# A change to a kernel

A Trainium2 kernel in raw Bass. Each change is traced through the code before it is run; then its result is given, and at the end why.

## The inputs

From the reference program:

~~~python
D_MODEL = 1024
BATCH = 1
SEQ = 512
DEPTH = 1
DEC_BATCH = 8
DEC_SEQ = 8
PAST_LEN = 512
PAGE_SIZE = 128
NSA_HEADS = 8
NSA_KV_HEADS = 2
NSA_GROUP = NSA_HEADS // NSA_KV_HEADS
HEAD_DIM = 64
CMP_LEN = 32
CMP_STRIDE = 16
CMP_HIDDEN = 4 * HEAD_DIM
SEL_BLOCK = 64
SEL_TOP = 16
WINDOW = 512
WIN_Q_BLOCK = 128
SEL_Q_BLOCK = 64
DN_HEADS = 8
DN_HEAD_DIM = 64
CONV_W = 4
DN_CHUNK = 64
NUM_BUCKETS = 32
MAX_DISTANCE = 128
N_GROUPS = 4
EXPERTS_PER_GROUP = 8
N_EXPERTS = N_GROUPS * EXPERTS_PER_GROUP
TOP_K_IN_GROUP = 2
D_EXPERT = D_MODEL // 4
EPS = 1e-6
NEG_INF = -1e30
F32 = jnp.float32
NSA_Q_DIM = NSA_HEADS * HEAD_DIM
NSA_KV_DIM = NSA_KV_HEADS * HEAD_DIM
DN_DIM = DN_HEADS * DN_HEAD_DIM
DN_CONV_DIM = 3 * DN_DIM
MIX_WIDTH = NSA_Q_DIM + DN_DIM
IN_SPLITS = (NSA_Q_DIM, NSA_KV_DIM, NSA_KV_DIM, NSA_KV_DIM, NSA_KV_DIM, NSA_KV_DIM, NSA_KV_DIM,
             3 * NSA_HEADS, DN_CONV_DIM, DN_HEADS, DN_HEADS, DN_DIM)
IN_DIM = sum(IN_SPLITS)
~~~

The reference program's inputs, by name, type and shape:

~~~text
x_prompt: float32 [1, 512, 1024]
x_sample: float32 [8, 8, 1024]
cache_cmp_k: float32 [1, 40, 128, 2, 64]
cache_cmp_v: float32 [1, 40, 128, 2, 64]
cache_sel_k: float32 [1, 40, 128, 2, 64]
cache_sel_v: float32 [1, 40, 128, 2, 64]
cache_win_k: float32 [1, 8, 512, 2, 64]
cache_win_v: float32 [1, 8, 512, 2, 64]
state_delta: float32 [1, 8, 8, 64, 64]
state_conv: float32 [1, 8, 3, 1536]
page_table: int32 [8, 4]
c_prompt: float32 [1, 1024]
c_sample: float32 [8, 1024]
rel_bias: float32 [32, 8]
w_ada: float32 [1, 1024, 6144]
b_ada: float32 [1, 6144]
norm_mix_g: float32 [1, 1024]
norm_ffn_g: float32 [1, 1024]
w_in: float32 [1, 1024, 3368]
cmp_pos_k: float32 [1, 32, 64]
cmp_w1_k: float32 [1, 2048, 256]
cmp_w2_k: float32 [1, 256, 64]
cmp_pos_v: float32 [1, 32, 64]
cmp_w1_v: float32 [1, 2048, 256]
cmp_w2_v: float32 [1, 256, 64]
conv_w: float32 [1, 4, 1536]
dn_a_log: float32 [1, 8]
dn_dt_bias: float32 [1, 8]
dn_norm_g: float32 [1, 64]
w_out: float32 [1, 1024, 1024]
router_group_w: float32 [1, 1024, 4]
router_group_b: float32 [1, 4]
router_expert_w: float32 [1, 1024, 32]
router_expert_b: float32 [1, 32]
expert_w_gate: float32 [1, 32, 1024, 256]
expert_w_up: float32 [1, 32, 1024, 256]
expert_w_down: float32 [1, 32, 256, 1024]
final_norm_g: float32 [1024]
~~~

## The kernel

This version passes the check below. Parts that the changes do not touch are left out, as marked.

~~~python
from contextlib import ExitStack
import math
import numpy as np
import concourse.bass as bass
from concourse import mybir
F32 = mybir.dt.float32
I32 = mybir.dt.int32
ALU = mybir.AluOpType
ACT = mybir.ActivationFunctionType
AX = mybir.AxisListType.X
P = 128
D = 1024
# ... lines 13 to 15 left out
TS = 8
NTOK = SEQ + NB * TS
TILES = 5
PT = SEQ // P
# ... lines 20 to 27 left out
HD = 64
# ... lines 29 to 33 left out
BUCKETS = 32
MAXDIST = 128
DNH = 8
CONVD = 3 * DNH * HD
CW = 4
NE = 32
# ... lines 40 to 57 left out
def bucket_edges():
    half = BUCKETS // 2
    edges, last = [], -1
# ... lines 61 to 70 left out
        self.eng, self.sem, self.n = eng, sem, 0
# ... lines 72 to 83 left out
def stage_front(nc, m, sb, sem, t, outs):
    PS = m.PS
# ... lines 86 to 112 left out
    before = lambda n, e: sum(o == e for o in own[:n + 1])
# ... lines 114 to 118 left out
    with ExitStack() as ctx:
        def tb(name, shape):
            return ctx.enter_context(nc.sbuf_tensor(name, shape, F32))
# ... lines 122 to 147 left out
        raw = [m.raw[:, s].rearrange("p (j n) -> p j n", n=P) for s in range(2)]
        block = ctx.enter_context(nc.Block())
        def evacuate(eng, n, copy, done):
# ... lines 151 to 153 left out
            if chan:
                if g == QG:
                    copy(m.qT[:, i, :].rearrange("p (b n) -> p b n", b=2), PS[:, b:b + 2, 0:HALF]).then_inc(done, 1)
                else:
# ... lines 158 to 160 left out
                    copy(m.xc[:, ch, CW - 1 + SEQ:].rearrange("p (b j) -> p b j", j=TS + CW - 1)[:, :, CW - 1:],
                         PS[:, b + 1, SEQ - HALF:HALF].rearrange("p (b j) -> p b j", j=TS)).then_inc(done, 1)
            else:
# ... lines 164 to 166 left out
                if i == PT:
                    copy(dst[:, 0:w // 2], PS[0:r, b, 0:w // 2])
                    copy(dst[:, w // 2:], PS[r:2 * r, b, 0:w // 2]).then_inc(done, 1)
# ... lines 170 to 173 left out
                copy(dst, src).then_inc(done, 1)
        BANK = [0, 1, 2, 3, 4, 1, 3, 5]
        @block.sync
        def _(sp):
# ... lines 178 to 202 left out
            sp.dma_start(m.pt[:, :], t["page_table"].rearrange("b p -> (b p)").unsqueeze(0)).then_inc(pt_in, 16)
# ... lines 204 to 233 left out
        def _(pool):
            link = Chain(pool, pchain)
            link(nc.gpsimd.memset(m.ident[:], 0.0))
            nc.gpsimd.affine_select(out=m.ident[:], in_=m.ident[:], compare_op=ALU.not_equal, fill=1.0, base=0,
                                    pattern=[[-1, P]], channel_multiplier=1).then_inc(ident_ok, 1)
# ... lines 239 to 242 left out
            link(nc.gpsimd.affine_select(out=m.before[:], in_=m.ones[:], compare_op=ALU.is_gt, fill=0.0, base=0,
                                         pattern=[[1, P]], channel_multiplier=-1))
            link(nc.gpsimd.affine_select(out=m.seen[:], in_=m.ones[:, 0:1], compare_op=ALU.is_ge, fill=0.0, base=1 - CMP_LEN,
                                         pattern=[[0, 1]], channel_multiplier=1))
            link = Chain(pool, masks)
            for i, c in enumerate((HD, TS)):
                nb = P // c
                u = m.same[:, i, :].rearrange("p (b j) -> p b j", j=c)
                link(nc.gpsimd.memset(m.same[:, i, :], 1.0))
                link(nc.gpsimd.affine_select(out=u, in_=u, compare_op=ALU.is_ge, fill=0.0, base=0,
                                             pattern=[[-c, nb], [0, c]], channel_multiplier=1))
                link(nc.gpsimd.affine_select(out=u, in_=u, compare_op=ALU.is_ge, fill=0.0, base=c - 1,
                                             pattern=[[c, nb], [0, c]], channel_multiplier=-1))
                link(nc.gpsimd.affine_select(out=m.upinc[:, i, :], in_=m.same[:, i, :], compare_op=ALU.is_ge,
                                             fill=0.0, base=0, pattern=[[1, P]], channel_multiplier=-1))
                link(nc.gpsimd.tensor_scalar(upneg[:, i, :], m.upinc[:, i, :], 1.0, 1e30, ALU.subtract, ALU.mult))
            for c in range(2):
                link(nc.gpsimd.tensor_copy(m.chunk[:, c, :].rearrange("p (a j) -> p a j", j=HD),
                                           m.same[:, 0, c * HD:(c + 1) * HD].unsqueeze(1).to_broadcast([P, 2, HD])))
            link(nc.gpsimd.tensor_copy(m.bmask[:, :], m.same[:, 1, 0:NB * TS:TS]))
            for l in range(6):
                w = 2 ** l
# ... lines 265 to 273 stand in the diff
                link(nc.gpsimd.tensor_copy(m.levelC[r], level[r, :, r]))
                link(nc.gpsimd.tensor_copy(m.upincC[r], m.upinc[r, :, r]))
                link(nc.gpsimd.tensor_copy(m.upnegC[r], upneg[r, :, r]))
                link(nc.gpsimd.tensor_copy(m.identC[r], m.ident[r, r]))
            pool.wait_ge(rb_ok, 2 * (BUCKETS + 1) + 1)
# ... lines 279 to 289 left out
        def _(act):
# ... lines 291 to 311 left out
            for j in range(2, 4):
                nc.scalar.copy(rowsA[:, j * 512:(j + 1) * 512], PS[strip(j), 6, :]).then_inc(row_a, 1)
# ... lines 314 to 327 left out
        def _(dve):
# ... lines 329 to 336 left out
            for v in range(2):
                bias(V.memset(rrow[:, v, :], NEG))
                for b in range(BUCKETS):
# ... lines 340 to 342 left out
                    V.tensor_copy(rrow[:, v, a:z], rbT[:, b:b + 1].to_broadcast([H, z - a])).then_inc(rb_ok, 1)
# ... lines 344 to 354 left out
            V.tensor_tensor(both, PS[:, 7, 128:128 + 2 * KD * NSEQ].rearrange("p (k s) -> p k s", s=NSEQ),
                            vecT[:, 0:2 * KD].unsqueeze(2).to_broadcast([P, 2 * KD, NSEQ]), ALU.add).then_inc(modT_ok, 1)
# ... lines 357 to 396 left out
        def _(pe):
# ... lines 398 to 404 left out
            nc.tensor.transpose(PS[:, 4, 0:3 * KD], vecs, m.ident[96:96 + 3 * KD, 96:96 + 3 * KD]).then_inc(v_ps, 1)
# ... lines 406 to 411 left out
            def turn(k):
                for i in range(PT):
                    last = nc.tensor.transpose(PS[:, BANK[k], i * P:(i + 1) * P], xt(i)[:, k * P:(k + 1) * P], m.ident[:, :])
                last.then_inc(xT_ps, 1)
# ... lines 416 to 492 left out
        nc.tensor.matmul(bank, lhs, rhs, start=True, stop=True)
def load_pages(nc, eng, first, last, m, pool_rows, dst, done):
    with nc.Fori(first, last, engines=[eng.engine]) as b:
# ... lines 496 to 500 left out
    with nc.Fori(first, last, engines=[eng.engine]) as b:
# ... lines 502 to 506 left out
def stage_middle(nc, m, sb, sem, t, outs):
    PS = m.PS
# ... lines 509 to 529 left out
    with ExitStack() as ctx:
        def tb(name, shape):
            return ctx.enter_context(nc.sbuf_tensor(name, shape, F32))
# ... lines 533 to 543 left out
        raw = [m.raw[:, s].rearrange("p (j n) -> p j n", n=P) for s in range(2)]
# ... lines 545 to 698 left out
        def _(dve):
# ... lines 700 to 760 left out
            V.tensor_tensor(m.gbm[:, :, :], m.bmask[:, :].unsqueeze(2).to_broadcast([P, NB, DNH]),
                            m.g[:, PT, :].unsqueeze(1).to_broadcast([P, NB, DNH]), ALU.mult).then_inc(mask_ok, 1)
            dve.wait_ge(y_ok, QK)
            for i in range(0, TILES, 2):
                dve.wait_ge(kv_ps, i + 1)
                V.tensor_copy(m.kvt[:, i, :], PS[:, 4 + 2 * (i % 2):6 + 2 * (i % 2), :].rearrange("p b n -> p (b n)")).then_inc(kv_v, 1)
# ... lines 767 to 770 left out
            V.tensor_tensor(m.cum[:, 2], m.cum[:, 1], m.cum[:, 0], ALU.subtract).then_inc(cum_ok, 1)
# ... lines 772 to 881 left out
                                  start=(c == 0), stop=(c == NHC - 1))
            last.then_inc(out_ps, 1)
def stage_delta(nc, m, sb, sem, t, outs):
    PS = m.PS
    ss_in = sem("ss_in")
# ... lines 887 to 893 stand in the diff
    zero_in, zeroed = sem("d_zero_in"), sem("d_zeroed")
    M4 = DNH // 2
    R = NB * TS
    C = HD
    W = DNH * C
# ... lines 899 to 919 stand in the diff
        mxf = m.mixT[:, 0:M4, :].rearrange("p c n -> p (c n)")
        vf, osq = mxf[:, 0:W], mxf[:, W:2 * W]
        zero = mxf[0:R, 2 * W:2 * W + D]
        S, Sd = tb("S", [P, M4, 2, HD]), tb("Sd", [P, M4, HD])
        oss = tb("oss", [P, TILES, 2, DNH])
        xcf = m.xc[:, :, :].rearrange("p c n -> p (c n)")
        vm = xcf[0:R, 0:NB * W].rearrange("p (b n) -> p b n", b=NB)
        gsp, bsp, gbc, egb = [xcf[:, x * W:(x + 1) * W] for x in range(4)]
        dm = xcf[:, 4 * W:6 * W].rearrange("p (s n) -> p s n", s=2)
# ... lines 929 to 935 left out
        r3 = lambda a: a.rearrange("p (h d) -> p h d", d=HD)
# ... lines 937 to 939 left out
        blk = lambda e, mm: slice(e * HW + mm * C, e * HW + (mm + 1) * C)
        head = lambda e, mm: slice((2 * mm + e) * HD, (2 * mm + e + 1) * HD)
        spread8 = lambda a: a.unsqueeze(1).to_broadcast([P, DNH, C])
        @block.sync
        def _(sp):
# ... lines 945 to 947 left out
            sp.wait_ge(zero_in, 1)
            sp.dma_start(m.h2_dram.ap()[NTOK:NTOK + NT, :], zero[0:NT]).then_inc(zeroed, 16)
            sp.wait_ge(s_ok, C2)
            for e in range(2):
                sp.dma_start(outs[8][0, 0].rearrange("(m e) k v -> e k m v", e=2)[e], S[half[e], :, e]).then_inc(sto, 16)
            sp.wait_ge(ss_ok, M4)
            for mm in range(M4):
                for e in range(2):
                    sp.dma_start(outs[16][0].rearrange("b (m e) k v -> e m k b v", e=2)[e, mm], Sn[half[e], mm]).then_inc(m.state_out, 16)
# ... lines 957 to 959 left out
        def _(pool):
            G_ = nc.gpsimd
            link = Chain(pool, pchain)
            def spreads(i):
                v = VAR[i]
                pool.wait_ge(a_ps, i)
                G_.tensor_tensor(r4(gsp), em(g[:, i, :]), over(m.upincC[:, v, :]), ALU.mult).then_inc(sp_ok, 1)
                G_.tensor_tensor(r4(bsp), em(beta[:, i, :]), over(m.identC[:, :]), ALU.mult).then_inc(sp_ok, 1)
                if i >= 2:
                    pool.wait_ge(qk_ok, i - 1)
                G_.tensor_tensor(r4(dm[:, i % 2, :]), em(cum[:, 0, i, :]), over(m.upnegC[:, v, :]), ALU.subtract).then_inc(cn_ok, 1)
                pool.wait_ge(b_ps, i)
                G_.tensor_copy(r3(gbc), bc(g[:, i, :])).then_inc(sp_ok, 1)
            def scaled(i):
# ... lines 974 to 976 left out
                G_.tensor_tensor(v3, v3, bc(beta[:, i, :]), ALU.mult).then_inc(kv_ok, 1)
            def queries(i):
                pool.wait_ge(egb_ok, i + 1)
                pool.wait_ge(c_ps, i + 1)
                q = m.yT[:, 0:M4, i * P:(i + 1) * P]
                last = G_.tensor_tensor(q, q, egb.rearrange("p (m n) -> p m n", n=P), ALU.mult)
                if i == PT:
                    link(last)
                    for mm in range(M4):
# ... lines 986 to 1006 stand in the diff
            queries(4)
            pool.wait_ge(ss_in, 32)
            for e in range(2):
                if e:
                    pool.wait_ge(sn_ok, 1)
                G_.tensor_tensor(Sn[half[e]], Ss[half[e]].rearrange("p b m v -> p m b v"),
                                 egls[half[e], :, e::2].rearrange("p b m -> p m b").unsqueeze(3).to_broadcast([HD, M4, NB, HD]), ALU.mult).then_inc(sn_ok, 1)
        @block.scalar
        def _(act):
            def pair_decay(i):
                act.wait_ge(d_in, i + 1)
                nc.scalar.activation(dm[:, i % 2, :], dm[:, i % 2, :], ACT.Exp).then_inc(d_exp, 1)
            def query_decay(i):
                act.wait_ge(b_ps, i + 1)
                if i:
# ... lines 1022 to 1031 stand in the diff
                nc.scalar.copy(o(i)[half[c], :], PS[half[1 - c], 6, :]).then_inc(o_ok, 1)
            def square(i):
                if i:
# ... lines 1035 to 1067 stand in the diff
            act.wait_ge(v_ok, C2 + 1)
# ... lines 1069 to 1078 stand in the diff
        def _(dve):
            link = Chain(dve, chain)
            V = nc.vector
            def pair_decay(i):
                dve.wait_ge(a_ps, i + 1)
                if i:
                    dve.wait_ge(cn_ok, i)
                V.tensor_tensor(dm[:, i % 2, :], PS[:, BANKS[i][0], :], dm[:, i % 2, :], ALU.subtract).then_inc(d_in, 1)
            def with_beta(i):
                dve.wait_ge(d_exp, i + 1)
                V.tensor_tensor(bt[:, i % 4, :], PS[:, BANKS[i][1], :], dm[:, i % 2, :], ALU.mult).then_inc(b1_ok, 1)
            def couplings(i):
                x = BANKS[i][3]
                two = lambda a: a.rearrange("p (e n) -> p e n", e=2)
                dve.wait_ge(c_ps, i + 1)
                dve.wait_ge(b1_ok, i + 1)
                V.tensor_tensor(two(bt[:, i % 4, :]), PS[:, x:x + 2, 0:HW], two(bt[:, i % 4, :]), ALU.mult).then_inc(bt_ok, 1)
                V.tensor_tensor(two(qk[:, i, :]), PS[:, x:x + 2, HW:W], two(dm[:, i % 2, :]), ALU.mult).then_inc(qk_ok, 1)
            def norm(i, part):
                if part == 0:
                    dve.wait_ge(o_sq, i + 1)
                    V.reduce_sum(oss[:, i, 0, :], r3(osq), AX).then_inc(o_ss, 1)
                else:
                    dve.wait_ge(o_rt, i + 1)
# ... lines 1103 to 1133 stand in the diff
                    dve.wait_ge(zero_ok, 1)
                else:
                    dve.wait_ge(s_ok, n)
                for e in range(2):
                    last = V.tensor_tensor(Sd[half[e]], S[half[e], :, e], egl[half[e], c, i, e::2].unsqueeze(2).to_broadcast([HD, M4, HD]), ALU.mult)
                link(last)
                dve.wait_ge(ws_ps, n + 1)
                dve.wait_ge(u_ok, i + 1)
                if n >= 2:
                    dve.wait_ge(so_ps, n - 1)
                V.tensor_tensor(vf[half[c], :], U[half[c], i % 2, :], PS[half[c], 7, :], ALU.subtract).then_inc(v_ok, 1)
            def new_state(n):
                dve.wait_ge(sk_ps, n + 1)
                for e in range(2):
                    last = V.tensor_tensor(S[half[e], :, e], Sd[half[e]], PS[half[e], 7, 0:HW].rearrange("p (m v) -> p m v", v=HD), ALU.add)
# ... lines 1149 to 1165 stand in the diff
                if x in CHUNK_AT:
# ... lines 1167 to 1189 stand in the diff
            r = slice(0, R)
            dve.wait_ge(so_ps, C2)
            dve.wait_ge(ws_ps, C2 + 1)
            dve.wait_ge(u_ok, PT + 1)
            V.tensor_tensor(vf[r, :].rearrange("p (m e v) -> p e m v", e=2, v=HD), U[r, PT % 2, :].rearrange("p (m e v) -> p e m v", e=2, v=HD),
                            PS[r, 4:6, 0:HW].rearrange("p e (m v) -> p e m v", v=HD), ALU.subtract).then_inc(v_ok, 1)
            dve.wait_ge(v_ok, C2 + 1)
            dve.wait_ge(qg_ok, TILES)
            V.tensor_tensor(vm[:, 0:NB // 2, :], vf[r, :].unsqueeze(1).to_broadcast([R, NB // 2, W]),
                            m.bmask[r, 0:NB // 2].unsqueeze(2).to_broadcast([R, NB // 2, W]), ALU.mult).then_inc(vm_v, 1)
# ... lines 1200 to 1208 left out
        def _(pe):
            MM = nc.tensor.matmul
            col = lambda mm: slice(mm * P, (mm + 1) * P)
            blocks = [(e, mm, c) for e in range(2) for mm in range(M4) for c in range(2)]
            def prep_a(i):
                if i == 2:
                    pe.wait_ge(egb_ok, 2)
                    pe.wait_ge(b1_ok, 2)
                elif i >= 3:
                    pe.wait_ge(qk_ok, i)
                if i:
                    pe.wait_ge(sp_ok, 3 * i - 1)
                MM(PS[:, BANKS[i][0], :], m.same[:, 0, :], gsp, start=True, stop=True)
                MM(PS[:, BANKS[i][1], :], m.same[:, 0, :], bsp, start=True, stop=True).then_inc(a_ps, 1)
            def prep_b(i):
                if i >= 2:
                    pe.wait_ge(d_in, i + 1)
                if i:
                    pe.wait_ge(sp_ok, 3 * i)
                for mm in range(M4):
                    last = MM(PS[:, BANKS[i][2], col(mm)], gbc[:, col(mm)], m.upinc[:, VAR[i], :], start=True, stop=True)
                last.then_inc(b_ps, 1)
            def prep_c(i):
                if i == 1:
                    pe.wait_ge(qk_ok, 1)
                elif i >= 2:
                    pe.wait_ge(egb_ok, i + 1)
                    pe.wait_ge(b1_ok, i + 1)
                x = BANKS[i][3]
                for e, mm, c in blocks:
                    tok = slice(i * P + c * C, i * P + (c + 1) * C)
                    kT, q = m.yT[half[e], M4 + mm, tok], m.yT[half[e], mm, tok]
                    MM(PS[half[c], x + e, mm * C:(mm + 1) * C], kT, kT, start=True, stop=True)
                    last = MM(PS[half[c], x + e, HW + mm * C:HW + (mm + 1) * C], kT, q, start=True, stop=True)
# ... lines 1243 to 1298 stand in the diff
                pe.wait_ge(w_ok, i + 1)
                if n:
                    pe.wait_ge(s_ok, n)
                else:
                    pe.wait_ge(qk_ok, PT + 1)
# ... lines 1304 to 1311 left out
            def to_state(n):
                i, c = n // 2, n % 2
                pe.wait_ge(v_ok, n + 1)
                for mm in range(M4):
                    for e in range(2):
                        last = MM(PS[half[e], 7, mm * HD:(mm + 1) * HD], kg[half[c], i, head(e, mm)], vf[half[c], head(e, mm)], start=True, stop=True)
                last.then_inc(sk_ps, 1)
                for e, mm, _ in blocks[::2]:
                    last = MM(PS[half[1 - c], 6, head(e, mm)], qk[half[c], i, blk(e, mm)], vf[half[c], head(e, mm)],
                              start=False, stop=True, skip_group_check=True)
                last.then_inc(so_ps, 1)
            prep_a(0)
            prep_c(0)
            prep_b(0)
# ... lines 1326 to 1365 stand in the diff
                        last = MM(PS[0:R, 4 + e, mm * HD:(mm + 1) * HD], wm[half[e], mm, b * R:(b + 1) * R], Ss[half[e], b, mm, :], start=(b == 0), stop=(b == NB - 1))
            last.then_inc(ws_ps, 1)
            pe.wait_ge(qg_ok, PT + 1)
            pe.wait_ge(o_ok, C2)
            pe.wait_ge(s_ok, C2)
            for mm in range(M4):
                for b in range(NB):
                    for e in range(2):
                        last = MM(PS[0:R, 6 + e, mm * HD:(mm + 1) * HD], qgm[half[e], mm, b * R:(b + 1) * R], Ss[half[e], b, mm, :],
# ... lines 1375 to 1381 left out
            pe.wait_ge(u_ok, PT + 1)
            pe.wait_ge(o_T, 3)
# ... lines 1384 to 1394 left out
def stage_attention(nc, m, sb, sem, t, outs):
    PS = m.PS
# ... lines 1397 to 1438 left out
    at = lambda p: pieces.index(p)
    last_of = lambda u: at(turn_pieces(u)[-1])
    with ExitStack() as ctx:
        def tb(name, shape):
            return ctx.enter_context(nc.sbuf_tensor(name, shape, F32))
# ... lines 1444 to 1519 left out
        def _(act):
# ... lines 1521 to 1535 left out
            def take_turned(u):
                kind, br, a, g = units[u]
                for piece in turn_pieces(u):
# ... lines 1539 to 1543 left out
                    if kind == "p":
                        k = KV * P * min(2, a + 1 - 2 * x)
                        nc.scalar.copy(pT(u)[:, x * 4 * P:x * 4 * P + k], b[:, 0:k]).then_inc(pt_a, 1)
# ... lines 1547 to 1669 left out
        def _(pe):
# ... lines 1671 to 1674 left out
            def keys(s):
                for piece in key_pieces(s):
# ... lines 1677 to 1681 left out
                    bank = PS[:, 4 + n % 2, :]
# ... lines 1683 to 1721 left out
            def turn(u):
                kind, br, a, g = units[u]
                pe.wait_ge(n_ok, u + 1)
                for piece in turn_pieces(u):
                    n, x = at(piece), piece[2]
                    free(n)
                    bank = PS[:, 4 + n % 2, :]
# ... lines 1729 to 1744 left out
            def values(u):
# ... lines 1746 to 1749 left out
                bank = PS[:, 6 + out_of(u) % 2, :]
# ... lines 1751 to 1789 left out
T = 64
# ... lines 1791 to 1793 left out
RING = 6
# ... lines 1795 to 1798 left out
ORDER = [x for e in range(NE) for x in [("over", o) for o in range(NOV) if BEFORE[o] == e] + [("base", e)]]
# ... lines 1800 to 1810 left out
    for half in range(2):
        cols = slice(half * 512, (half + 1) * 512)
        sp.dma_start(w_out_parts(m)[:, :, cols], t["w_out"][0].rearrange("(c p) n -> p c n", p=P)[:, :, cols]).then_inc(m.wo_in[half], 16)
def stage_moe(nc, m, sb, sem, t, outs):
    PS = m.PS
# ... lines 1816 to 1828 left out
    with ExitStack() as ctx:
        def tb(name, shape, dt=F32):
            return ctx.enter_context(nc.sbuf_tensor(name, shape, dt))
# ... lines 1832 to 1875 left out
        lm, C = tb("lm", [P, TILES, NE]), tb("C", [P, TILES, NE])
# ... lines 1877 to 1881 left out
        def _(sp):
            def load_base(n):
                e, done = ORDER[n][1], bw_in[n % RING]
# ... lines 1885 to 1903 left out
            for n in range(RING, NT):
# ... lines 1905 to 1908 left out
                else:
# ... lines 1910 to 1912 left out
                    done = bw_in[n % RING]
# ... lines 1914 to 1970 left out
        def _(pe):
# ... lines 1972 to 2024 left out
            def turn(n):
                if n >= 2:
                    pe.wait_ge(t_ok, n - 1)
                pe.wait_ge(r_in[n % XR], 16 * (n // XR + 1))
                for c in range(KD):
                    last = nc.tensor.transpose(PS[:, n % 2, c * T:(c + 1) * T], xr[:, n % XR, c * P:(c + 1) * P], m.ident[R, R])
                last.then_inc(t_ps, 1)
            def gate_up(n):
# ... lines 2033 to 2037 left out
                def products():
                    for q in range(KD):
                        s = dict(start=(q == 0), stop=(q == KD - 1))
                        MM(PS[R, b, 0:DE], xT[:, n % 2, q, :], wg[:, q, :], **s)
                        last = MM(PS[Q, b, 0:DE], xT[:, n % 2, q, :], wu[:, q, :], **s)
                    return last
# ... lines 2044 to 2058 left out
            def down_products(n):
# ... lines 2060 to 2067 left out
                def products():
                    for c in range(DC):
                        s = dict(start=(c == 0), stop=(c == DC - 1))
                        MM(PS[R, b, :], heT[:, n % 2, c, :], wd[:, c, 0:HALF], **s)
                        last = MM(PS[Q, b, :], heT[:, n % 2, c, :], wd[:, c, HALF:], **s)
                    return last
# ... lines 2074 to 2163 left out
        def _(dve):
# ... lines 2165 to 2178 left out
            def turned(i):
                dve.wait_ge(hT_ps, i + 1)
                r = ROWS[i]
                V.tensor_copy(hT[:, i % 2, :, 0:r], PS[:, 4:6, :].rearrange("p b (k n) -> p (b k) n", n=P)[:, :, 0:r]).then_inc(hT_ok, 1)
# ... lines 2183 to 2316 left out
def build(nc, ins, outs):
    t = ins
    with ExitStack() as ctx:
        def sb(name, shape, dt=F32):
            return ctx.enter_context(nc.sbuf_tensor(name, shape, dt))
        held = []
        def sem(name):
            held.append(nc.alloc_semaphore(name))
            return held[-1]
# ... lines 2326 to 2331 left out
        m.PS = ctx.enter_context(nc.psum_tensor("PS", [P, 8, 512], F32))
# ... lines 2333 to 2336 left out
        m.ident = sb("ident", [P, P])
        m.ones = sb("ones", [P, P])
        m.before = sb("before", [P, P])
# ... lines 2340 to 2352 left out
        with ExitStack() as att:
# ... lines 2354 to 2356 left out
            with ExitStack() as dn:
                m.same = dn.enter_context(nc.sbuf_tensor("same", [P, 2, P], F32))
# ... lines 2359 to 2361 left out
                m.levelC = dn.enter_context(nc.sbuf_tensor("levelC", [P, 6, HD], F32))
                m.identC = dn.enter_context(nc.sbuf_tensor("identC", [P, HD], F32))
# ... lines 2364 to 2378 left out
            m.V = att.enter_context(nc.sbuf_tensor("V", [P, 2, NB * PAGES, P], F32))
# ... lines 2380 to 2410 left out
~~~

## The check

Each version is built for the chip and then run in the instruction-level simulator with its race detector on. The run must end, and the outputs must be finite and agree with the reference within bounds. A version can fail by a data race, a semaphore race, a deadlock, NaN or inf, wrong values, a read of memory that it has not written, or a refusal by the build. The simulator fills memory that was never written with NaN and refuses most reads of bytes that still belong to an earlier tile.

## Change 1, to the kernel above

~~~diff
--- before.py
+++ after.py
@@ -265,9 +265,9 @@
                 nb = P // (2 * w)
                 link(nc.gpsimd.memset(level[:, l, :], 1.0))
                 u = level[:, l, :].rearrange("p (b s j) -> p b s j", s=2, j=w)
-                link(nc.gpsimd.affine_select(out=u, in_=u, compare_op=ALU.is_ge, fill=0.0, base=-w,
-                                             pattern=[[-2 * w, nb], [-P, 2], [0, w]], channel_multiplier=1))
-                link(nc.gpsimd.affine_select(out=u, in_=u, compare_op=ALU.is_ge, fill=0.0, base=2 * w - 1,
+                link(nc.gpsimd.affine_select(out=u, in_=u, compare_op=ALU.is_ge, fill=0.0, base=-w if l else -P,
+                                             pattern=[[-2 * w, nb], [-P if l else P, 2], [0, w]], channel_multiplier=1))
+                link(nc.gpsimd.affine_select(out=u, in_=u, compare_op=ALU.is_ge, fill=0.0, base=2 * w - 1 if l else 0,
                                              pattern=[[2 * w, nb], [0, 2], [0, w]], channel_multiplier=-1))
             for c in range(2):
                 r = slice(c * HD, (c + 1) * HD)
@@ -887,7 +887,8 @@
     chain, pchain = sem("d_chain"), sem("d_pchain")
     sp_ok, cn_ok, a_ps, b_ps, c_ps = [sem("d_" + x) for x in ("sp_ok", "cn_ok", "a_ps", "b_ps", "c_ps")]
     egb_ok, d_in, d_exp, b1_ok, bt_ok, qk_ok, kv_ok, qg_ok = [sem("d_" + x) for x in ("egb_ok", "d_in", "d_exp", "b1_ok", "bt_ok", "qk_ok", "kv_ok", "qg_ok")]
-    lp_ps, lp_ok, lt_ps, lt_ok, wu_ps, w_ok, u_ok = [sem("d_" + x) for x in ("lp_ps", "lp_ok", "lt_ps", "lt_ok", "wu_ps", "w_ok", "u_ok")]
+    lp_ps, lp_ok, lt_ps, lt_ok, w_ps, u_ps, w_ok, u_ok = [sem("d_" + x) for x in ("lp_ps", "lp_ok", "lt_ps", "lt_ok", "w_ps", "u_ps", "w_ok", "u_ok")]
+    y1_ok, y0_ok, bw_ps, bw_ok, tt_ps, tt_ok = [sem("d_" + x) for x in ("y1_ok", "y0_ok", "bw_ps", "bw_ok", "tt_ps", "tt_ok")]
     ws_ps, v_ok, sk_ps, so_ps, s_ok, o_ok, zero_ok = [sem("d_" + x) for x in ("ws_ps", "v_ok", "sk_ps", "so_ps", "s_ok", "o_ok", "zero_ok")]
     o_sq, o_ss, o_rt, o_fin, o_ps, o_T = [sem("d_" + x) for x in ("o_sq", "o_ss", "o_rt", "o_fin", "o_ps", "o_T")]
     sto, su_ps, qs_ps, vm_v, vm_a, sn_ok, ss_ok = [sem("d_" + x) for x in ("sto", "su_ps", "qs_ps", "vm_v", "vm_a", "sn_ok", "ss_ok")]
@@ -899,21 +900,30 @@
     HW = M4 * C
     C2 = 2 * PT
     assert R == C and NB * R <= 512 and W == 512
-    PAIRS = [[(0, l), (1, l)] for l in range(6)] + [[(2, l), (3, l)] for l in range(6)] + [[(4, l)] for l in range(3)]
+    LAST = [5] * PT + [2]
+    PAIRS = [[(0, l), (1, l)] for l in range(1, 6)] + [[(2, l), (3, l)] for l in range(1, 6)] + [[(4, l)] for l in range(1, 3)]
+    TURNED = [[(0, 0), (1, 0)]] + [[(i, l) for i, l in s if l < LAST[i]] for s in PAIRS]
+    TURNED[5] = [(2, 0), (3, 0)]
+    TURNED[10] = [(4, 0)]
     SEQ_L = [x for s in PAIRS for x in s]
-    LEVELS = [6] * PT + [3]
-    lv = lambda i, l: SEQ_L.index((i, l)) + 1
-    CHUNK_AT = {7: 0, 8: 1, 9: 2, 10: 3, 12: 4, 13: 5, 14: 6}
+    SEQ_T = [x for s in TURNED for x in s]
+    lv = lambda i, l, h: 2 * SEQ_L.index((i, l)) + h + 1
+    tn = lambda i, l, e: 2 * SEQ_T.index((i, l)) + e + 1
+    CHUNK_AT = {5: 0, 6: 1, 7: 2, 8: 3, 10: 4, 11: 5}
     BANKS = [(0, 1, 4, 2), (5, 6, 7, 2), (6, 7, 6, 6), (6, 7, 6, 6), (6, 7, 6, 6)]
-    OUT_BANK = [1, 5, 1, 4, 5]
+    OUT_BANK = [2, 3, 1, 4, 5]
+    bank = lambda i, h: 2 * (i % 2) + h
     half = [slice(0, C), slice(C, P)]
     with ExitStack() as ctx:
         def tb(name, shape):
             return ctx.enter_context(nc.sbuf_tensor(name, shape, F32))
         beta, g, cum, ecum, bcum, egl, egls = m.beta, m.g, m.cum, m.ecum, m.bcum, m.egl, m.egls
         qk = tb("qk", [P, TILES, W])
-        T, Y, Pm, U = [m.raw[:, 0, x * 2 * W:(x + 1) * 2 * W].rearrange("p (s n) -> p s n", s=2) for x in range(4)]
+        T = tb("T", [P, 2, W])
+        Y = m.raw[:, 0, 0:4 * W].rearrange("p (s n) -> p s n", s=4)
+        Pm, U = [m.raw[:, 0, x * 2 * W:(x + 1) * 2 * W].rearrange("p (s n) -> p s n", s=2) for x in (2, 3)]
         bt = m.raw[:, 1, 0:4 * W].rearrange("p (s n) -> p s n", s=4)
+        btq, Yq, Pmq = [a.rearrange("p s (q h n) -> p s q h n", h=2, n=C) for a in (bt, Y, Pm)]
         Ss = m.raw[:, 1, 4 * W:8 * W].rearrange("p (b m v) -> p b m v", b=NB, v=HD)
         kg = tb("kg", [P, TILES, W])
         wT = tb("wT", [P, 2, 2, M4, C])
@@ -986,21 +996,20 @@
                         last = G_.tensor_copy(m.yT[:, 2 * M4 + mm, 0:NB * 72].rearrange("p (b x) -> p b x", x=72)[:, :, 0:TS],
                                               m.yT[:, mm, PT * P:PT * P + R].rearrange("p (b j) -> p b j", j=TS))
                 last.then_inc(qg_ok, 1)
+            spreads(1)
+            queries(0)
+            spreads(2)
+            queries(1)
             G_.memset(zero, 0.0).then_inc(zero_in, 1)
-            pool.wait_ge(zero_in, 1)
-            spreads(1)
             link(G_.memset(S[:, :, :, :].rearrange("p m e v -> p (m e v)"), 0.0))
-            queries(0)
-            queries(1)
-            spreads(2)
+            queries(2)
+            spreads(3)
             scaled(0)
             scaled(1)
-            queries(2)
-            spreads(3)
+            queries(3)
+            spreads(4)
             link(G_.memset(qgm, 0.0))
             G_.memset(wm[:, :, :], 0.0).then_inc(zero_ok, 1)
-            queries(3)
-            spreads(4)
             scaled(2)
             scaled(3)
             scaled(4)
@@ -1022,10 +1031,20 @@
                     act.wait_ge(qg_ok, i)
                 nc.scalar.activation(egb, PS[:, BANKS[i][2], :], ACT.Exp).then_inc(egb_ok, 1)
             def take_u(i):
-                act.wait_ge(wu_ps, i + 1)
+                act.wait_ge(u_ps, i + 1)
                 if i >= 2:
                     act.wait_ge(v_ok, 2 * (i - 1))
-                nc.scalar.copy(U[:, i % 2, :], PS[:, i % 2, :]).then_inc(u_ok, 1)
+                nc.scalar.copy(U[:, i % 2, :], PS[:, 4, :]).then_inc(u_ok, 1)
+            def swapped(i):
+                act.wait_ge(bw_ps, i + 1)
+                act.wait_ge(y1_ok, i + 1)
+                for c in range(2):
+                    last = nc.scalar.copy(btq[half[1 - c], i % 4, :, c, :], PS[half[1 - c], 4 + i % 2, 0:HW].rearrange("p (q n) -> p q n", n=C))
+                last.then_inc(bw_ok, 1)
+            def turned(i, l):
+                for e in range(2):
+                    act.wait_ge(tt_ps, tn(i, l, e))
+                    nc.scalar.copy(T[:, i % 2, e * HW:(e + 1) * HW], PS[:, bank(i, e), 0:HW]).then_inc(tt_ok, 1)
             def take_out(n):
                 i, c = n // 2, n % 2
                 act.wait_ge(so_ps, n + 1)
@@ -1035,33 +1054,57 @@
                     act.wait_ge(o_ss, i)
                 act.wait_ge(o_ok, min(2 * i + 2, C2 + 1))
                 nc.scalar.activation(osq, o(i), ACT.Square).then_inc(o_sq, 1)
+            def root(i):
                 act.wait_ge(o_ss, i + 1)
                 nc.scalar.activation(oss[:, i, 1, :], oss[:, i, 0, :], ACT.Sqrt, scale=1.0 / HD, bias=m.eps[:, 0:1]).then_inc(o_rt, 1)
             def out_T(i):
                 w = ROWS[i]
                 act.wait_ge(o_ps, i + 1)
                 nc.scalar.copy(m.mixT[:, M4:2 * M4, i * P:i * P + w], PS[:, OUT_BANK[i], :].rearrange("p (c n) -> p c n", n=P)[:, :, 0:w]).then_inc(o_T, 1)
-            for i in range(PT):
-                pair_decay(i)
-                query_decay(i)
+            pair_decay(0)
+            query_decay(0)
+            pair_decay(1)
+            query_decay(1)
+            for i in range(2):
+                swapped(i)
+                turned(i, 0)
+            for x in range(4):
+                if x % 2 == 0:
+                    pair_decay(2 + x // 2)
+                for y in TURNED[x + 1]:
+                    turned(*y)
+                if x % 2 == 0:
+                    query_decay(2 + x // 2)
+                else:
+                    swapped(2 + x // 2)
             pair_decay(PT)
+            query_decay(PT)
+            turned(2, 0)
             take_u(0)
+            turned(3, 0)
             take_u(1)
-            query_decay(PT)
-            take_out(0)
-            take_out(1)
-            square(0)
-            take_out(2)
-            take_out(3)
+            for x in range(5, 9):
+                take_out(CHUNK_AT[x])
+                for y in TURNED[x + 1]:
+                    turned(*y)
+                if x == 6:
+                    square(0)
+                    swapped(PT)
+                elif x == 8:
+                    square(1)
+            root(0)
+            turned(4, 0)
             take_u(2)
+            root(1)
             take_u(3)
-            square(1)
             take_out(4)
+            turned(4, 1)
             take_out(5)
             square(2)
             out_T(0)
+            take_u(4)
             take_out(6)
-            take_u(4)
+            root(2)
             out_T(1)
             take_out(7)
             square(3)
@@ -1069,10 +1112,12 @@
             act.wait_ge(qg_ok, TILES)
             for b in range(NB // 2, NB):
                 nc.scalar.activation(vm[:, b, :], vf[0:R, :], ACT.Copy, scale=m.bmask[0:R, b:b + 1]).then_inc(vm_a, 1)
+            root(3)
             out_T(2)
             act.wait_ge(so_ps, C2 + 1)
             nc.scalar.copy(o(PT)[0:R, :].rearrange("p (m e v) -> p e m v", e=2, v=HD), PS[0:R, 6:8, 0:HW].rearrange("p e (m v) -> p e m v", v=HD)).then_inc(o_ok, 1)
             square(PT)
+            root(PT)
             out_T(3)
             out_T(PT)
         @block.vector
@@ -1103,31 +1148,32 @@
                     link(V.reciprocal(oss[:, i, 1, :], oss[:, i, 1, :]))
                     link(V.tensor_tensor(r3(o(i)), r3(o(i)), bc(oss[:, i, 1, :]), ALU.mult))
                     V.tensor_tensor(o(i), o(i), m.z[:, i, Z_DG:Z_DG + W], ALU.mult).then_inc(o_fin, 1)
+            def first_inverse(i):
+                y = r3(Y[:, i % 4, :])
+                dve.wait_ge(bt_ok, i + 1)
+                if i == PT:
+                    dve.wait_ge(u_ps, 1)
+                V.tensor_tensor(y, r3(bt[:, i % 4, :]), spread8(m.levelC[:, 0, :]), ALU.mult).then_inc(y1_ok, 1)
+                dve.wait_ge(y1_ok, i + 1)
+                V.tensor_tensor(y, spread8(m.identC[:, :]), y, ALU.subtract).then_inc(y0_ok, 1)
             def mask(i, l):
-                s = i % 2
-                dve.wait_ge(lp_ps, lv(i, l))
-                V.tensor_tensor(r3(Pm[:, s, :]), r3(PS[:, s, :]), spread8(m.levelC[:, l, :]), ALU.mult).then_inc(lp_ok, 1)
-                if l == 0:
-                    dve.wait_ge(lp_ok, lv(i, l))
-                    V.tensor_tensor(r3(T[:, s, :]), spread8(m.identC[:, :]), r3(Pm[:, s, :]), ALU.subtract)
+                for h in range(2):
+                    dve.wait_ge(lp_ps, lv(i, l, h))
+                    V.tensor_tensor(Pmq[:, i % 2, :, h, :], PS[:, bank(i, h), 0:HW].rearrange("p (q n) -> p q n", n=C),
+                                    m.levelC[:, l, :].unsqueeze(1).to_broadcast([P, M4, C]), ALU.mult).then_inc(lp_ok, 1)
             def step(i, l):
-                s = i % 2
-                dve.wait_ge(lt_ps, lv(i, l))
-                if l == 0:
-                    V.tensor_tensor(r3(Y[:, s, :]), spread8(m.identC[:, :]), r3(PS[:, 4 + s, :]), ALU.subtract).then_inc(lt_ok, 1)
-                else:
-                    if l < LEVELS[i] - 1:
-                        V.tensor_tensor(T[:, s, :], T[:, s, :], PS[:, 2 + s, :], ALU.subtract)
-                    V.tensor_tensor(Y[:, s, :], Y[:, s, :], PS[:, 4 + s, :], ALU.subtract).then_inc(lt_ok, 1)
+                for h in range(2):
+                    y = Yq[:, i % 4, :, h, :]
+                    dve.wait_ge(lt_ps, lv(i, l, h))
+                    V.tensor_tensor(y, y, PS[:, bank(i, h), 0:HW].rearrange("p (q n) -> p q n", n=C), ALU.subtract).then_inc(lt_ok, 1)
             def take_w(i):
-                s = i % 2
-                dve.wait_ge(wu_ps, i + 1)
+                dve.wait_ge(w_ps, i + 1)
                 if i < PT:
-                    V.tensor_copy(wT[:, s].rearrange("p c m n -> p c (m n)"), PS[:, 2 + 2 * s:4 + 2 * s, 0:HW]).then_inc(w_ok, 1)
+                    V.tensor_copy(wT[:, i % 2].rearrange("p c m n -> p (c m n)"), PS[:, 5, :]).then_inc(w_ok, 1)
                 else:
                     dve.wait_ge(zero_ok, 1)
                     V.tensor_copy(wm[:, :, :].rearrange("p m (b x) -> p m b x", x=72)[:, :, :, 0:TS],
-                                  PS[:, 2, 0:HW].rearrange("p (m b j) -> p m b j", m=M4, j=TS)).then_inc(w_ok, 1)
+                                  PS[:, 5, 0:HW].rearrange("p (m b j) -> p m b j", m=M4, j=TS)).then_inc(w_ok, 1)
             def new_values(n):
                 i, c = n // 2, n % 2
                 if n == 0:
@@ -1149,17 +1195,25 @@
                 last.then_inc(s_ok, 1)
             pair_decay(0)
             with_beta(0)
+            couplings(0)
+            first_inverse(0)
             pair_decay(1)
-            couplings(0)
             with_beta(1)
             couplings(1)
-            early = {0: [(pair_decay, 2)], 1: [(with_beta, 2)], 2: [(couplings, 2)], 3: [(pair_decay, 3)], 4: [(with_beta, 3)], 5: [(couplings, 3)],
-                     6: [(with_beta, 4), (couplings, 4)]}
+            first_inverse(1)
             for x, pair in enumerate(PAIRS):
                 for i, l in pair:
                     mask(i, l)
-                for f, i in early.get(x, []):
-                    f(i)
+                if x in (0, 2, 4):
+                    pair_decay(2 + x // 2)
+                elif x in (1, 3, 5):
+                    couplings(2 + x // 2)
+                if x == 5:
+                    take_w(1)
+                elif x == 9:
+                    norm(1, 0)
+                elif x == 10:
+                    take_w(3)
                 if x in CHUNK_AT:
                     new_values(CHUNK_AT[x])
                 step(*pair[0])
@@ -1167,23 +1221,23 @@
                     new_state(CHUNK_AT[x])
                 for y in pair[1:]:
                     step(*y)
-                if x == 5:
-                    pair_decay(4)
+                if x in (0, 2, 4):
+                    with_beta(2 + x // 2)
+                elif x in (1, 3, 5):
+                    first_inverse(2 + x // 2)
+                if x == 4:
                     take_w(0)
-                    take_w(1)
+                elif x == 7:
+                    norm(0, 0)
                 elif x == 9:
-                    norm(0, 0)
+                    take_w(2)
+                    norm(0, 1)
                 elif x == 10:
-                    norm(0, 1)
-                elif x == 11:
-                    take_w(2)
-                    take_w(3)
-                    norm(1, 0)
-                elif x == 12:
                     norm(1, 1)
-                elif x == 14:
-                    norm(2, 0)
-                    take_w(4)
+            new_values(6)
+            norm(2, 0)
+            take_w(4)
+            new_state(6)
             new_values(7)
             new_state(7)
             norm(2, 1)
@@ -1243,56 +1297,68 @@
                 last.then_inc(c_ps, 1)
             def turn_out(i):
                 pe.wait_ge(o_fin, i + 1)
-                if i == 0:
-                    pe.wait_ge(u_ok, PT)
-                elif i == 2:
-                    pe.wait_ge(o_T, 1)
                 for c in range(M4):
                     last = nc.tensor.transpose(PS[:, OUT_BANK[i], col(c)], o(i)[:, col(c)], m.ident[:, :])
                 last.then_inc(o_ps, 1)
+            def swap(i):
+                pe.wait_ge(bt_ok, i + 1)
+                if i == 0:
+                    pe.wait_ge(egb_ok, 1)
+                elif i == 2:
+                    pe.wait_ge(bw_ok, 1)
+                elif i == 3:
+                    pe.wait_ge(bw_ok, 2)
+                elif i == PT:
+                    pe.wait_ge(u_ok, 2)
+                for c in range(2):
+                    last = MM(PS[half[1 - c], 4 + i % 2, 0:HW], m.ident[half[c], half[c]], btq[half[c], i % 4, :, 1 - c, :], start=True, stop=True)
+                last.then_inc(bw_ps, 1)
+            def turn(i, l):
+                if l:
+                    pe.wait_ge(lt_ok, lv(i, l, 1))
+                else:
+                    pe.wait_ge(y0_ok, i + 1)
+                    if i >= 2:
+                        pe.wait_ge(lt_ok, lv(i - 2, LAST[i - 2], 1))
+                for e in range(2):
+                    for x in range(2):
+                        last = nc.tensor.transpose(PS[:, bank(i, e), col(x)], Y[:, i % 4, e * HW + x * P:e * HW + (x + 1) * P], m.ident[:, :])
+                    last.then_inc(tt_ps, 1)
             def level_p(i, l):
-                s = i % 2
-                if l:
-                    pe.wait_ge(lt_ok, lv(i, l - 1))
+                pe.wait_ge(tt_ok, tn(i, l - 1, 1))
+                if l == 1:
+                    pe.wait_ge(bw_ok, i + 1)
+                for h in range(2):
+                    for q in range(M4):
+                        for c in range(2):
+                            at = slice(q * P + c * C, q * P + (c + 1) * C)
+                            last = MM(PS[half[c], bank(i, h), q * C:(q + 1) * C], bt[half[h], i % 4, at], T[half[h], i % 2, at], start=True, stop=True)
+                    last.then_inc(lp_ps, 1)
+            def level_t(i, l):
+                for h in range(2):
+                    pe.wait_ge(lp_ok, lv(i, l, h))
+                    for q in range(M4):
+                        for c in range(2):
+                            r = half[c]
+                            last = MM(PS[r, bank(i, h), q * C:(q + 1) * C], Pmq[r, i % 2, q, h, :], Yq[r, i % 4, q, h, :], start=True, stop=True)
+                    last.then_inc(lt_ps, 1)
+            def products(i):
+                pe.wait_ge(kv_ok, i + 1)
+                pe.wait_ge(lt_ok, lv(i, LAST[i], 1))
+                if i:
+                    pe.wait_ge(w_ok, i)
                 else:
-                    pe.wait_ge(bt_ok, i + 1)
-                    if i >= 2:
-                        pe.wait_ge(u_ok, i - 1)
+                    pe.wait_ge(bw_ok, PT)
                 for e, mm, c in blocks:
-                    r, x = half[c], blk(e, mm)
-                    if l == 0:
-                        last = MM(PS[r, s, x], bt[r, i % 4, x], m.ident[r, r], start=True, stop=True)
-                    else:
-                        last = MM(PS[r, s, x], bt[r, i % 4, x], T[r, s, x], start=True, stop=True)
-                last.then_inc(lp_ps, 1)
-            def level_t(i, l):
-                s = i % 2
-                pe.wait_ge(lp_ok, lv(i, l))
-                if l == 0 and i < 2:
-                    pe.wait_ge(egb_ok, 1)
-                    pe.wait_ge(d_in, 2)
-                if l == 0 and i >= 2:
-                    pe.wait_ge(w_ok, 2 if i < PT else PT)
-                if l == 1:
-                    pe.wait_ge(qk_ok, 2)
+                    last = MM(PS[half[e], 5, c * HW + mm * C:c * HW + (mm + 1) * C], m.kvt[half[c], i, head(e, mm)], Y[half[c], i % 4, blk(e, mm)], start=True, stop=True)
+                last.then_inc(w_ps, 1)
+                if i:
+                    pe.wait_ge(u_ok, i)
+                if i == 2:
+                    pe.wait_ge(bw_ok, PT + 1)
                 for e, mm, c in blocks:
-                    r, x = half[c], blk(e, mm)
-                    if l == 0:
-                        last = MM(PS[r, 4 + s, x], Pm[r, s, x], m.ident[r, r], start=True, stop=True)
-                    else:
-                        if l < LEVELS[i] - 1:
-                            MM(PS[r, 2 + s, x], Y[r, s, x], Pm[r, s, x], start=True, stop=True)
-                        last = MM(PS[r, 4 + s, x], Pm[r, s, x], Y[r, s, x], start=True, stop=True)
-                last.then_inc(lt_ps, 1)
-            def products(i):
-                s = i % 2
-                pe.wait_ge(kv_ok, i + 1)
-                pe.wait_ge(lt_ok, lv(i, LEVELS[i] - 1))
-                for e, mm, c in blocks:
-                    MM(PS[half[c], s, head(e, mm)], Y[half[c], s, blk(e, mm)], m.kvt[half[c], i, W + (2 * mm + e) * HD:W + (2 * mm + e + 1) * HD], start=True, stop=True)
-                for e, mm, c in blocks:
-                    last = MM(PS[half[e], 2 + 2 * s + c, mm * C:(mm + 1) * C], m.kvt[half[c], i, head(e, mm)], Y[half[c], s, blk(e, mm)], start=True, stop=True)
-                last.then_inc(wu_ps, 1)
+                    last = MM(PS[half[c], 4, head(e, mm)], Y[half[c], i % 4, blk(e, mm)], m.kvt[half[c], i, W + (2 * mm + e) * HD:W + (2 * mm + e + 1) * HD], start=True, stop=True)
+                last.then_inc(u_ps, 1)
             pair = lambda mm: S[:, mm].rearrange("p e v -> p (e v)")
             def from_state(n):
                 i, c = n // 2, n % 2
@@ -1326,40 +1392,56 @@
             prep_a(1)
             prep_b(1)
             prep_c(1)
-            early = {0: prep_a, 1: prep_b, 2: prep_c, 3: prep_a, 4: prep_b, 5: prep_c}
+            for i in range(2):
+                swap(i)
+                turn(i, 0)
             for x, pr in enumerate(PAIRS):
+                if x in (6, 7, 8, 11):
+                    from_state(CHUNK_AT[x])
                 for y in pr:
                     level_p(*y)
-                if x in early:
-                    early[x](2 + x // 3)
-                if x == 6:
-                    prep_c(4)
-                if x in CHUNK_AT:
+                if x in (0, 2, 4):
+                    prep_a(2 + x // 2)
+                elif x in (1, 3, 5):
+                    prep_c(2 + x // 2)
+                if x == 5:
+                    products(1)
+                elif x == 10:
+                    products(3)
+                if x in (5, 10):
                     from_state(CHUNK_AT[x])
                 level_t(*pr[0])
                 if x in CHUNK_AT:
                     to_state(CHUNK_AT[x])
                 for y in pr[1:]:
                     level_t(*y)
-                if x == 5:
-                    prep_a(4)
+                if x in (0, 2, 4):
+                    prep_b(2 + x // 2)
+                if x == 4:
+                    turn(2, 0)
                     products(0)
-                    products(1)
-                    prep_b(4)
-                elif x == 11:
+                    turn(3, 0)
+                elif x == 9:
+                    turn(4, 0)
                     products(2)
-                    products(3)
-                elif x == 13:
-                    turn_out(0)
-                elif x == 14:
-                    turn_out(1)
-                    products(4)
+                else:
+                    for y in TURNED[x + 1]:
+                        turn(*y)
+                if x in (1, 3):
+                    swap(2 + x // 2)
+                elif x == 6:
+                    swap(PT)
+            turn_out(0)
+            from_state(6)
+            products(4)
+            to_state(6)
+            turn_out(1)
             from_state(7)
             to_state(7)
             turn_out(2)
             pe.wait_ge(ss_in, 32)
             pe.wait_ge(w_ok, PT + 1)
-            pe.wait_ge(o_T, 2)
+            pe.wait_ge(u_ok, PT + 1)
             for mm in range(M4):
                 for b in range(NB):
                     for e in range(2):
~~~

### Trace

1. Hunks in order.
- Stage front: the level-0 mask changes its base and pattern. It touches `level` and later `m.levelC`.
- Semaphores: `wu_ps` splits into `w_ps` and `u_ps`; six names are added.
- Tables: `PAIRS` starts at l=1 and has 12 entries; `TURNED`, `tn`, a two-half `lv`, `CHUNK_AT`, `OUT_BANK` and `bank(i, h)` (banks 0-3) are new or changed. `T` becomes its own tile, `Y` has four slots, and `Pm`, `U` and `bt` keep their places in `m.raw`.
- Pool: `spreads`, `queries`, `scaled` and the memsets are reordered, and one `zero_in` wait goes.
- Scalar: `swapped`, `turned` and `root` are added, and `take_u` reads bank 4.
- Vector: `first_inverse` is added, `mask` and `step` go by halves, and `take_w` reads bank 5.
- PE: `swap` (banks 4/5) and `turn` (banks 0-3) are added; the levels use banks 0-3, and `products` uses bank 5 for w and bank 4 for u.

2. Mask. For l=0, w=1 and value = -128 + p - 2b + 128s. At s=0 this needs p >= 128+2b, which never holds; at s=1 it needs p >= 2b. The second select, 2b - p >= 0, leaves row 2b, column 2b+1. The old mask held row 2b+1, column 2b, so level 0 is transposed. `first_inverse` computes I - bt*mask directly instead of transposing the masked transpose. The two agree. Other levels are unchanged.

3. Head layout. Column block e*4+mm is (q, h) with q=2e+mm//2 and h=mm%2. `swap` sends `btq[half[c], ..., 1 - c, :]` to rows half[1-c], and `swapped` stores it at position c. Afterwards `btq[half[h], q, c]` holds chunk c of head (q,h). `turn` puts the transpose of Y for chunk c at `T[half[h], q*P + c*C]`. So `level_p` multiplies matching blocks and lands in half[c]. ACT overwrites `bt` only after `bw_ps` (PE read) and `y1_ok` (DVE read). Values agree.

4. Turn counts. `SEQ_T` is (0,0),(1,0),(0,1),...,(1,4),(2,0),(3,0),...,(3,4),(4,0),(4,1). PE issues two at the start, TURNED[1..4] for x=0..3, (2,0) and (3,0) at x=4, TURNED[6..9] for x=5..8, (4,0) at x=9 and (4,1) at x=10. ACT takes them in that order. TURNED[12] exists and is empty. `lv(0,5,1)` = 2*8+1+1 = 18, the increments after x=4. Counts close.

5. Does the start deadlock or reuse a bank early? `swap(0)` writes bank 4 after `egb_ok` 1, the read of `prep_b(0)`. `turn(0,0)` writes banks 0 and 1 after `y0_ok` 1, which follows `with_beta(0)` through `b1_ok` and `bt_ok`. `turn(1,0)` writes banks 2 and 3 after `y0_ok` 2; the DVE read of `couplings(1)` precedes it, and the Trainium skill gives ScalarE/VectorE strict FIFO. x=0: `prep_a(2)` needs `egb_ok` 2, `b1_ok` 2 and `sp_ok` 5; Pool's `spreads(2)` now runs before `queries(1)` and needs only `a_ps` 2, `qk_ok` 1 and `b_ps` 2. `query_decay(2)` needs `qg_ok` 2, which `queries(1)` gives from `egb_ok` 2 and `c_ps` 2. No cycle.

6. Middle, x=4 and 5. PE issues `turn(2,0)`, `products(0)`, `turn(3,0)`; ACT issues `turned(2,0)`, `take_u(0)`, `turned(3,0)`, `take_u(1)`. `products(1)` waits `w_ok` 1 (DVE, end of x=4) and `u_ok` 1. DVE at x=5 runs `couplings(4)`, `take_w(1)`, `new_values(0)`; PE runs `prep_c(4)`, `products(1)`, `from_state(0)`. `first_inverse(4)` reuses Y slot 0 after `u_ps` 1. `with_beta(4)` reuses bt slot 0 after `mask(0,5)`, which waited for the last `level_p` on it. Closed.

7. End. `swap(4)` at x=6 waits `u_ok` 2 for bank 4, and `products(2)` waits `bw_ok` 5 before u. `norm(1,0)` at x=9 needs `square(1)`, issued by ACT at x=8 after `norm(0,0)` at x=7. `root(0)` needs `o_ss` 1. `products(4)` needs `w_ok` 4 and `u_ok` 4, both earlier. `take_u(4)` needs `v_ok` 6, from chunk 5 at x=11. `turn_out(0)` and `turn_out(1)` write banks 2 and 3, free since `products(3)` waited `lv(3, 5, 1)`. Banks 4 and 5 for the last states wait `u_ok` 5 and `w_ok` 5. No cycle is seen; the waits inside `scaled` and `from_state` are left out.

8. Removed `pool.wait_ge(zero_in, 1)`: the next memset goes to `S`, a separate tile from `zero`, and sync keeps its own wait. Closed.

9. Are shapes legal? `take_w` copies `PS[:, 5, :]`, [P,512], into `"p c m n -> p (c m n)"`, [P,512]; the old source was [P,2,256]. `swap` reads a [64,4,64] moving operand into a [64,256] output. Element counts match, 512 and 256. Whether the builder wants equal shapes is not shown, so this stays a small risk. The space sum for `T` (4 KiB) cannot be formed.

10. Do PE row tiles share a bank? In `level_p` the operands sit on half[h] and the output is `PS[half[c], bank(i, h), ...]`, so each row tile has its own bank. In `level_t`, `swap` and the u part of `products`, the two row tiles write different partition halves of a bank.

11. The w part writes `PS[half[e], 5, c * HW + mm * C:...]` from `m.kvt[half[c], ...]` and `Y[half[c], ...]`. First trips of `blocks`: (e,mm,c) = (0,0,0) reads rows 0-63 and writes partitions 0-63 of bank 5, columns 0-63. (0,0,1) reads rows 64-127 and writes partitions 0-63 of bank 5, columns 256-319. Middle: (0,3,1) and (1,0,0) change half. Last: (1,3,0) and (1,3,1) both write partitions 64-127 of bank 5.

12. Does anything order the neighbours? Only one `last.then_inc(w_ps, 1)` follows all 16, with no wait between them. The removed code used bank `2 + 2 * s + c`, one bank per row tile. The PSUM page of the Trainium skill states that two TensorE writes from different row tiles of one tiling mode into one bank × quadrant raise a collision, columns notwithstanding, and that software must order them. Here M=64 and N=64 columns per matmul, above the 4-column threshold measured there. TensorE queue order alone does not keep concurrent row tiles apart. This stands as a conflict.

13. Weighing. Masks, layout, counts and bank handovers between engines close. The one printed fault is the row-tile collision in bank 5, met first in `products(0)` on every schedule. What is uncertain is whether the checker models two TensorE writes as conflicting. After it comes the shape question of step 9. A PSUM bank conflict is the forecast, with sizeable room for a pass if that case goes unmodelled.

Verdict before the run: it fails with a data race (chance of passing: 45 in 100).

### Result

The version failed with a data race.

~~~text
PsumBankConflict: PSUM bank conflict (core 0): PE WRITE(PS) and the earlier PE WRITE(PS) both use PSUM bank 5, partitions 0-31, and nothing orders them: the earlier instruction is PE instruction #1489 and engine PE is only synchronized with PE instructions through #1464. PSUM collision: two Tensor Engine matmuls from different row tiles (stationary operands at SBUF partitions 0 and 64, tiling mode 64x64) write the same PSUM bank quadrant (partitions 0-63 and 0-63) without ordering. The PE array runs different row tiles of one tiling mode concurrently; on trn2 this is NRT error 1004 (PSUM_COLLISION) at 4 or more fp32 columns per matmul and silently wrong sums at 1-2 columns.
Prior Instruction I-3932 :  PE Matmult wait:S[d_bw_ok]>=4 out=[dt.float32@PS_set+2560:[[4096, 64], [1, 64]]] in=[dt.float32@late_set:[[8192, 64], [1, 64]], dt.float32@kvt_set:[[5120, 64], [1, 64]]] start_tensor_calc=True stop_tensor_calc=True tile_size=(64, 64) tile_position=(0, 0) 
Current Instruction I-3933 :  PE Matmult out=[dt.float32@PS_set+2816:[[4096, 64], [1, 64]]] in=[dt.float32@late_set+524288:[[8192, 64], [1, 64]], dt.float32@kvt_set+327680:[[5120, 64], [1, 64]]] start_tensor_calc=True stop_tensor_calc=True tile_size=(64, 64) tile_position=(64, 0) 
~~~

## Trying a fix

Steps 11 and 12 found it: I-3932 and I-3933 are the first two w products of `products(0)`, at element offsets 2560 and 2816, columns 0 and 256 of bank 5. A repair must complete row tile 0 before row tile 64 starts; no free second bank is needed.

~~~diff
--- before.py
+++ after.py
@@ -1168,5 +1168,5 @@
                     V.tensor_tensor(y, y, PS[:, bank(i, h), 0:HW].rearrange("p (q n) -> p q n", n=C), ALU.subtract).then_inc(lt_ok, 1)
             def take_w(i):
-                dve.wait_ge(w_ps, i + 1)
+                dve.wait_ge(w_ps, 2 * (i + 1))
                 if i < PT:
                     V.tensor_copy(wT[:, i % 2].rearrange("p c m n -> p (c m n)"), PS[:, 5, :]).then_inc(w_ok, 1)
@@ -1350,7 +1350,11 @@
                 else:
                     pe.wait_ge(bw_ok, PT)
-                for e, mm, c in blocks:
-                    last = MM(PS[half[e], 5, c * HW + mm * C:c * HW + (mm + 1) * C], m.kvt[half[c], i, head(e, mm)], Y[half[c], i % 4, blk(e, mm)], start=True, stop=True)
-                last.then_inc(w_ps, 1)
+                for c in range(2):
+                    if c:
+                        pe.wait_ge(w_ps, 2 * i + 1)
+                    for e in range(2):
+                        for mm in range(M4):
+                            last = MM(PS[half[e], 5, c * HW + mm * C:c * HW + (mm + 1) * C], m.kvt[half[c], i, head(e, mm)], Y[half[c], i % 4, blk(e, mm)], start=True, stop=True)
+                    last.then_inc(w_ps, 1)
                 if i:
                     pe.wait_ge(u_ok, i)
~~~

All eight products of one row tile now finish before the other tile starts. `w_ps` reaches 2 per tile, matching `take_w`, and `w_ok` 1 to 4 keeps later increments behind each DVE wait. The new PE wait depends only on PE's own earlier matmul, so it adds no cycle. The u part, `level_p`, `level_t` and `swap` separate row tiles by bank or partition half. Left-out waits and the many reordered handovers may still hide a second fault, but a pass is likelier. Chance of passing: 80 in 100.

The patched version passed the check.

The pass confirms that completing the c=0 w products first clears the conflict, and that the doubled `w_ps` count closes; it was not run on a chip. The patch cures the fault and gives up the overlap of the two row tiles in bank 5. The sentence "A repair must complete row tile 0 before row tile 64 starts" is too strict: the reverse order, or a bank for each row tile, also separates them, and only writes to the same partition half of the bank need an order.

## Why change 1 failed

The rule is in the message and on the PSUM page of the Trainium skill: different row tiles of one tiling mode must not write one bank × quadrant at the same time, disjoint columns included, and software must order them. The old code used bank `2 + 2 * s + c`, one bank per row tile. A chip would be harmed: the page reports error 1004 at 4 or more fp32 columns per matmul, and these write 64 (not run on a chip here).

The trace in hindsight. The forecast before the run was right. Step 12 decided it. Step 13's doubt whether the checker models two TensorE writes is settled by the message; the shape question of step 9 and the possible cycles of step 7 did not stop the patched version. Step 7's close leaned on left-out waits, as it said. Step 4 has a false count: `lv(0,5,1)` is 18, but that is the count after (0, 5), the first pair of x=4; x=4 ends at 20 with (1, 5). The verdict did not rest on it, since `products(0)` waits only for 18.

To carry over. When a change alters where matmuls write in PSUM, or which rows their operands use, list for each bank and partition quadrant the row tiles that write it. Two row tiles of one tiling mode there must be ordered by completion, directly or through another engine's wait, or be moved to different banks or quadrants; disjoint columns are not enough.
